# A change to a kernel

A Trainium2 kernel in Tile. Each change is traced through the code before it is run; then its result is given, and at the end why.

## The inputs

From the reference program:

~~~python
D_MODEL = 1024
BATCH = 1
SEQ = 512
DEPTH = 1
MLA_HEADS = 8
MLA_Q_LORA = 256
MLA_KV_LORA = 128
MLA_NOPE = 64
MLA_ROPE = 32
MLA_V = 64
MLA_QK = MLA_NOPE + MLA_ROPE
MLA_WIDTH = MLA_HEADS * MLA_V
ROPE_THETA = 10000.0
FOX_HEADS = 8
FOX_HEAD_DIM = 64
FOX_WIDTH = FOX_HEADS * FOX_HEAD_DIM
Q_BLOCK = 128
IN_SPLIT_SIZES = (MLA_Q_LORA, MLA_KV_LORA, MLA_ROPE, FOX_WIDTH, FOX_WIDTH, FOX_WIDTH, FOX_HEADS, D_MODEL, D_MODEL)
IN_COLS = MLA_Q_LORA + MLA_KV_LORA + MLA_ROPE + 3 * FOX_WIDTH + FOX_HEADS + 2 * D_MODEL
N_EXPERTS = 64
N_GROUPS = 8
TOPK_GROUPS = 4
TOP_K = 6
D_EXPERT = 256
D_SHARED = 256
ROUTED_SCALE = 2.5
EXPERT_BLOCK = 128
N_MOD = 6
NORM_EPS = 1e-6
NEG_INF = -1e30
kernel_name = 'adaln_mla_fox_gated_hybrid_moe'
_drawn_inputs = setup_inputs
def setup_inputs(seed: int = 0) -> dict:
    key = jax.random.key(seed)
    ks = jax.random.split(key, 25)
    L, D, E = DEPTH, D_MODEL, N_EXPERTS
    def gain(k, shape):
        return 1.0 + 0.02 * jax.random.normal(k, shape, jnp.float32)
    offset = jax.random.randint(ks[2], (BATCH, 1), 0, 1024, dtype=jnp.int32)
    return {
        'x': jax.random.normal(ks[0], (BATCH, SEQ, D), jnp.float32),
        'c': jax.random.normal(ks[1], (BATCH, D), jnp.float32),
        'positions': jnp.arange(SEQ, dtype=jnp.int32)[None, :] + offset,
        'w_mod': dense_init(ks[3], (L, D, N_MOD * D), D, 0.5),
        'b_mod': 0.02 * jax.random.normal(ks[4], (L, N_MOD * D), jnp.float32),
        'g_mix_norm': gain(ks[5], (L, D)),
        'w_in': dense_init(ks[6], (L, D, IN_COLS), D),
        'b_forget': 1.0 + 3.0 * jax.random.uniform(ks[7], (L, FOX_HEADS), jnp.float32),
        'g_q_lat': gain(ks[8], (L, MLA_Q_LORA)),
        'w_q_up': dense_init(ks[9], (L, MLA_Q_LORA, MLA_HEADS * MLA_QK), MLA_Q_LORA),
        'g_kv_lat': gain(ks[10], (L, MLA_KV_LORA)),
        'w_kv_up': dense_init(ks[11], (L, MLA_KV_LORA, MLA_HEADS * (MLA_NOPE + MLA_V)), MLA_KV_LORA),
        'w_o_mla': dense_init(ks[12], (L, MLA_WIDTH, D), MLA_WIDTH),
        'w_o_fox': dense_init(ks[13], (L, FOX_WIDTH, D), FOX_WIDTH),
        'w_out': dense_init(ks[14], (L, D, D), D),
        'g_ffn_norm': gain(ks[15], (L, D)),
        'w_router': dense_init(ks[16], (L, D, E), D),
        'b_router': 0.01 * jax.random.normal(ks[17], (L, E), jnp.float32),
        'w_exp_gate': dense_init(ks[18], (L, E, D, D_EXPERT), D),
        'w_exp_up': dense_init(ks[19], (L, E, D, D_EXPERT), D),
        'w_exp_down': dense_init(ks[20], (L, E, D_EXPERT, D), D_EXPERT),
        'w_sh_gate': dense_init(ks[21], (L, D, D_SHARED), D),
        'w_sh_up': dense_init(ks[22], (L, D, D_SHARED), D),
        'w_sh_down': dense_init(ks[23], (L, D_SHARED, D), D_SHARED),
        'g_final': gain(ks[24], (D,)),
    }
def setup_inputs(seed=0):
    import zlib
    import numpy as np
    out = dict(_drawn_inputs(seed))
    spreads = {}
    factors = {'g_mix_norm': 3.602,
     'g_q_lat': 8.0,
     'g_kv_lat': 7.517,
     'g_final': 8.437,
     'g_ffn_norm': 2.889}
    for name, (base, spread) in spreads.items():
        noise = np.random.default_rng([zlib.crc32(name.encode()), seed]).standard_normal(out[name].shape)
        drawn = base * np.exp(spread * noise) if base else spread * noise
        out[name] = __import__('jax').numpy.asarray(drawn.astype(out[name].dtype))
    for name, factor in factors.items():
        out[name] = (out[name] * factor).astype(out[name].dtype)
    return out
~~~

## The kernel

This version passes the check below. Parts that the changes do not touch are left out, as marked.

~~~python
import math
from contextlib import ExitStack
import numpy as np
import concourse.bass as bass
import concourse.tile as tile
from concourse import mybir
from concourse.bass import ds
F32 = mybir.dt.float32
F32R = mybir.dt.float32r
BF = mybir.dt.bfloat16
I32 = mybir.dt.int32
I16 = mybir.dt.int16
# ... lines 13 to 15 left out
AX = mybir.AxisListType
PSUM = bass.MemoryType.PSUM
DRAM = bass.MemoryType.DRAM
D = 1024
S = 512
NT = S // 128
KD = D // 128
EPS = 1e-6
NEG = -1e30
MAGIC = 12582912.0
MAN, WB, LASTM = ["DVE", "Pool", "Activation"], 1, 1
WARM = 11, 26, 10
# ... lines 28 to 35 stand in the diff
HOLD = 0
HREST = (1, 2, 3)
FOL = 1
SEQ = (((2, 3), ()), ((3, 3), ["n0"]), ((2, 2), ()), ((3, 2), ["s0", "n1", "r0"]), ((2, 1), ()), ((3, 1), ["s1", "p0", "r1"]),
# ... lines 40 to 47 stand in the diff
UNITS = [3] * E0 + [4] + [3] * 10 + [2] * 41 + [1] * 8
def make_layout():
    small = [r for r in range(E0, 64) if UNITS[r] == 1]
    big = [r for r in range(E0, 64) if UNITS[r] > 2]
    mid = [r for r in range(E0, 64) if UNITS[r] == 2]
    head = [r for e in range(E0) for r in (e, small.pop(0))]
    spread = []
    for group in (big, mid):
        spread += [((i + 0.5) / len(group), r) for i, r in enumerate(group)]
    ranks = head + [r for _, r in sorted(spread)] + small
    layout, at = [], 0
    for r in ranks:
        pieces, left = [], UNITS[r]
        while left:
            n = min(left, 4 - at % 4)
            pieces.append((at // 4, at % 4, n, UNITS[r] - left))
            at, left = at + n, left - n
        layout.append((r, pieces))
    assert at % 4 == 0
    return layout, at // 4
LAYOUT, TILES = make_layout()
def two_pi_parts():
    rest, parts = 2.0 * math.pi, []
    for _ in range(3):
        e = math.floor(math.log2(rest)) - 7
        q = math.floor(rest / 2.0 ** e) * 2.0 ** e
        parts.append(q)
        rest -= q
    return parts + [rest]
def build(ctx, tc, a, out, dbg=None):
    nc = tc.nc
    V, A, G, PE, SP = nc.vector, nc.scalar, nc.gpsimd, nc.tensor, nc.sync
# ... lines 80 to 83 left out
    def pool(name, bufs=1, stack=ctx, **kw):
        if kw.get("space") is not DRAM:
            kw["reuse_waits"] = "tile"
        return stack.enter_context(tc.tile_pool(name=name, bufs=bufs, **kw))
    const = pool("const")
    dram = pool("dram", space=DRAM)
    ident = const.tile([128, 128], F32, name="ident")
    G.memset(ident, 1.0)
    G.affine_select(ident, ident, [[1, 128]], ALU.is_equal, 0.0, base=0, channel_multiplier=-1)
    ones = const.tile([128, 128], F32, name="ones")
    G.memset(ones, 1.0)
    mh = const.tile([128, 4], F32, name="mh")
    G.memset(mh, -0.5)
    modd = dram.tile([6 * D], F32, name="modd")
# ... lines 98 to 101 left out
    V.tensor_copy(identb, ident)
    tri = gp.tile([128, 128], BF, name="tri")
    G.memset(tri, 0.0)
    G.affine_select(tri, tri, [[-1, 128]], ALU.is_ge, NEG, base=0, channel_multiplier=1)
    gates = [[gp.tile([128, S], F32, name=f"gate{j}{b}") for b in range(KD)] for j in range(2)]
    p1 = ExitStack()
    hpool = pool("hpool", stack=p1, side="right")
# ... lines 109 to 111 left out
    wpool = pool("wpool", 2, stack=p1, side="right")
    ps = ExitStack()
    mm_p = pool("mm_p", 3, stack=ps, space=PSUM)
# ... lines 115 to 118 left out
    def warm(n):
        for _ in range(n):
            PE.matmul(idle[:, 0:128], ident, ident, start=True, stop=True)
    warm(WARM[0])
    def mm3(o, l, r, start, stop):
        PE.matmul(o, l[0], r[0], start=start, stop=False)
        PE.matmul(o, l[1], r[0], start=False, stop=False)
        return PE.matmul(o, l[0], r[1], start=False, stop=stop)
# ... lines 127 to 137 left out
    def up_weights():
# ... lines 139 to 142 left out
        for k in range(2):
            nH = lambda t: t[:, k, 0:4].rearrange("p a (b c) -> p (a b) c", c=64)
            rH = lambda t: t[:, k, 4:6].rearrange("p a (b c) -> p (a b) c", c=32)
            s0 = lambda t: t[:, k, 6:8].rearrange("p a (b c) -> p (a b) c", c=32)[:, :, 0:16]
            s1 = lambda t: t[:, k, 6:8].rearrange("p a (b c) -> p (a b) c", c=32)[:, :, 16:32]
            for sel, src in ((nH, wq[:, k, :, 0:64]), (rH, wq[:, k, :, 64:96]),
                             (s0, wq[:, k, :, 80:96]), (s1, wq[:, k, :, 64:80])):
# ... lines 150 to 158 left out
    def rope_tables():
        ropec = const.tile([128, 2], F32, name="ropec")
        SP.dma_start(ropec, a["rope_c"])
        SP.dma_start(posi.bitcast(I32), bass.AP(tensor=a["positions"].tensor, offset=a["positions"].offset,
                                                ap=[[0, 128], [1, S]]))
        V.tensor_copy(ang, posi.bitcast(I32))
# ... lines 165 to 167 left out
        V.tensor_scalar(cosT, cosT, MAGIC, None, op0=ALU.subtract)
        for n, c in enumerate(two_pi_parts()):
# ... lines 170 to 173 left out
        A.activation(sinT, ang, AF.Sin, scale=ropec[:, 1:2])
        A.activation(cosT, ang, AF.Sin, scale=0.5)
# ... lines 176 to 179 left out
    with ExitStack() as st:
# ... lines 181 to 183 left out
        vec = px.tile([24, 128], F32, name="vec", tag="mk", bufs=2)
        SP.dma_start(vec[0:16], a["b_mod"][:, 0:2 * D].rearrange("o (r c) -> (o r) c", c=128))
        SP.dma_start(vec[16:24], a["g_mix_norm"].rearrange("o (r c) -> (o r) c", c=128))
        x = px.tile([128, NT, D], F32, name="x")
# ... lines 188 to 190 left out
        def load_k(k):
            w = px.tile([128, 8, 256], F32, name="wm", bufs=3)
            SP.dma_start(w[:, :, 0:128], wmv[:, :, k * 128:(k + 1) * 128])
            SP.dma_start(w[:, :, 128:256], wmv[:, :, D + k * 128:D + (k + 1) * 128])
# ... lines 195 to 205 left out
        A.activation(ce, crow, AF.Exp, scale=-1.0)
        V.tensor_scalar(ce, ce, 1.0, None, op0=ALU.add)
# ... lines 208 to 218 left out
        heads = [mm_p.tile([128, S], F32, name=f"hd{j}", tag="mm") for j in range(3)]
# ... lines 220 to 238 left out
        def hidden_k(k):
            if k:
                shift_k(k)
            tp = tr_p.tile([128, S], F32, name="tp", tag="tr")
# ... lines 243 to 299 left out
    def w_chunk(c0, n=256):
# ... lines 301 to 377 left out
        for _ in range(n):
# ... lines 379 to 467 left out
    V.tensor_scalar(fg[fr], rf[fr], bf[fr], None, op0=ALU.add)
    A.activation(fe[fr], fg[fr], AF.Abs)
    A.activation(fe[fr], fe[fr], AF.Exp, scale=-1.0)
    A.activation(fe[fr], fe[fr], AF.Ln, bias=1.0)
    V.tensor_scalar(fg[fr], fg[fr], 0.0, None, op0=ALU.min)
# ... lines 473 to 492 left out
    def attention(logits, v, oH, oL, att):
        for b in range(4):
            PT = {}
            for h in (2 * b, 2 * b + 1):
# ... lines 497 to 510 left out
                for j in range(NT):
                    tp = tr_p.tile([128, S], F32, name="tp", tag="tr")
# ... lines 513 to 532 left out
    steps = mod_steps()
    dump("omH", f(omH))
    for n, _ in enumerate(gate_iter):
# ... lines 536 to 538 left out
        for _ in range(MODS):
# ... lines 540 to 566 left out
    for b in range(4):
# ... lines 568 to 573 left out
        tp = tr_p.tile([128, S], F32, name="tp", tag="tr")
# ... lines 575 to 577 left out
    for _ in steps:
        pass
    dump("vf", vf)
    p1.close()
    wegv, weuv, wedv = a["w_exp_gate"][0], a["w_exp_up"][0], a["w_exp_down"][0]
    late = []
    def push():
        if late:
            late.pop(0)()
    def load_gu(slot, e, parts=1):
        gu = slots[slot][0].tile([128, 2, KD, 256], F32, name="gu", tag=f"gu{slot}")
        for k in range(0, KD, KD // parts):
            for j, src in enumerate((wegv, weuv)):
# ... lines 591 to 593 left out
    def load_dn(slot, e):
        dn = slots[slot][1].tile([128, 2, D], F32, name="dn", tag=f"dn{slot}")
        SP.dma_start(dn, wedv[e].rearrange("o (p j) n -> (o p) j n", j=2))
        return dn
    def load_expert(slot, e, parts=1, now=True):
        gu = slots[slot][0].tile([128, 2, KD, 256], F32, name="gu", tag=f"gu{slot}")
        dn = slots[slot][1].tile([128, 2, D], F32, name="dn", tag=f"dn{slot}")
        if e is None:
            for j, n in enumerate(("w_sh_gate", "w_sh_up")):
# ... lines 603 to 606 left out
        for k in range(0, KD, KD // parts):
            for j, src in enumerate((wegv, weuv)):
                v = src[e].rearrange("o (p k) f -> (o p) k f", k=KD)
                moves.append((gu[:, j, k:k + KD // parts], v[:, k:k + KD // parts]))
        moves.append((dn, wedv[e].rearrange("o (p j) n -> (o p) j n", j=2)))
        for to, src in moves:
            if now:
                SP.dma_start(to, src)
            else:
                late.append(lambda to=to, src=src: SP.dma_start(to, src))
        return gu, dn
    WT, fixed = {}, [q for q, (rank, _) in enumerate(LAYOUT) if rank < E0]
# ... lines 619 to 638 left out
    gfe = wo.tile([128, D], F32, name="gfe", bufs=1)
    SP.dma_start(gfe, bass.AP(tensor=modd.tensor, offset=modd.offset + 5 * D, ap=[[0, 128], [1, D]]))
# ... lines 641 to 646 left out
    def branch(wo, j, b, oH, oL):
        if (j, b) not in raw:
            branch_raw(wo, j, b)
        wH, wL = parts.pop((j, b), None) or branch_split(wo, j, b)
        o = mm_p.tile([128, S], F32, name="o", tag="mm")
        for k in range(4):
            mm3(o, (wH[:, k], wL[:, k]), (oH[:, k], oL[:, k]), k == 0, k == 3)
        V.scalar_tensor_tensor(gates[j][b], gates[j][b], 1.0, o, op0=ALU.add, op1=ALU.mult)
# ... lines 655 to 665 left out
    slots.append([pool("wpd", 1, side="right")] * 2)
# ... lines 667 to 684 left out
    slots.append([wpc, wpb])
# ... lines 686 to 690 left out
    for b in range(KD):
        if b in PUSH:
            push()
        if b in SPL:
            chunks.append(out_split(len(chunks)))
# ... lines 696 to 698 left out
        for j, (H, L) in enumerate(mg):
# ... lines 700 to 704 left out
    NE, STRIDE, FAR = 64, 640, 1 << 20
    keep = pool("keep")
    acc = keep.tile([128, NT, D], F32, name="acc")
    gfb = gmb = keep.tile([128, D], F32, name="gmb")
    ab2 = keep.tile([128, 2, KD], F32, name="ab2")
    hs = keep.tile([128, 2, S], F32, name="hs")
    tb = keep.tile([128, TILES + 1, 2], I32, name="tb")
    h2d = dram.tile([S, D], F32, name="h2d")
    nst = ExitStack()
    np_ = pool("np", 1, stack=nst)
    rt = pool("rt", 1, stack=nst)
    h2T = np_.tile([128, KD, S], F32, name="h2T")
    st2 = np_.tile([128, 2, NT], F32, name="st2")
    bc = lambda ap, n=D: bass.AP(tensor=ap.tensor, offset=ap.offset, ap=[[0, 128], [1, n]])
    wr = rt.tile([128, KD, NE], F32, name="wr")
    brow = rt.tile([128, NE], F32, name="brow")
    iota_e = rt.tile([128, NE], F32, name="iota_e")
    G.iota(iota_e, pattern=[[1, NE]], base=0, channel_multiplier=0, allow_small_or_imprecise_dtypes=True)
    low8 = rt.tile([128, 8, 8], I32, name="low8")
    G.memset(low8, 1)
    G.affine_select(low8, low8, [[1, 8], [-1, 8]], ALU.is_gt, 0, base=0, channel_multiplier=0)
    onesb = rt.tile([128, 128], BF, name="onesb")
    G.memset(onesb, 1.0)
    before = rt.tile([128, 128], BF, name="before")
    G.affine_select(before, onesb, [[1, 128]], ALU.is_gt, 0.0, base=0, channel_multiplier=-1)
    ecol = rt.tile([128, 1], F32, name="ecol")
    G.iota(ecol, pattern=[[0, 1]], base=0, channel_multiplier=1, allow_small_or_imprecise_dtypes=True)
    tokid = rt.tile([128, NT], I32, name="tokid")
    G.iota(tokid, pattern=[[128, NT]], base=0, channel_multiplier=1)
    pays = [rt.tile([128, 6, 2], I32, name=f"pay{i}") for i in range(NT)]
    for i in range(NT):
        G.tensor_copy(pays[i][:, :, 0], tokid[:, i:i + 1].to_broadcast([128, 6]))
    pairs = rt.tile([128, NE], F32, name="pairs")
# ... lines 738 to 744 stand in the diff
    np2 = pool("np2", 1, stack=nst)
    SP.dma_start(gmb, bc(modd[2 * D:3 * D]))
    for _ in range(PUSH2[0]):
        push()
    for i in range(2):
        SP.dma_start(acc[:, i], xr[:, i])
    for c in (2, 3):
        for _ in range(PUSH2[c - 1]):
            push()
        if c > 2:
            out_raw(c)
        chunks.append(out_split(c))
    for _ in range(PUSH2[3]):
        push()
    while late:
        push()
    SP.dma_start(ab2[:, 0], modd[4 * D:5 * D].rearrange("(p k) -> p k", k=KD))
    SP.dma_start(ab2[:, 1], modd[3 * D:4 * D].rearrange("(p k) -> p k", k=KD))
    for i in range(2, NT):
        SP.dma_start(acc[:, i], xr[:, i])
    for q in range(5):
# ... lines 766 to 772 stand in the diff
    def out_proj(i, c, W):
        t = slice(i % 2 * 128, i % 2 * 128 + 128)
        mH, mL = mg[i // 2]
        n = slice(c * 256, c * 256 + 256)
        o = mm_p.tile([128, S], F32, name="o", tag="mm")
        for k in range(KD):
            last[0] = mm3(o[:, :256], (mH[:, k, t], mL[:, k, t]), (W[0][:, k], W[1][:, k]), k == 0, k == KD - 1)
        tt = np2.tile([128, 256], F32, name="tt")
        V.tensor_tensor(tt, o[:, :256], gmb[:, n], ALU.mult)
        (G if i < 2 else V).tensor_tensor(acc[:, i, n], acc[:, i, n], tt, ALU.add)
    def modulate(eng, out, src, k):
        if eng is A:
            A.activation(out, src, AF.Identity, bias=ab2[:, 1, k:k + 1], scale=ab2[:, 0, k:k + 1])
        else:
            V.tensor_scalar(out, src, ab2[:, 0, k:k + 1], ab2[:, 1, k:k + 1], op0=ALU.mult, op1=ALU.add)
    def norm2(i):
        t = slice(i * 128, (i + 1) * 128)
        h2p = np2.tile([128, KD, 128], F32, name="h2p", bufs=2)
        A.activation(h2p.rearrange("p k f -> p (k f)"), acc[:, i], AF.Square, accum_out=st2[:, 0, i:i + 1])
        V.tensor_scalar(st2[:, 0, i:i + 1], st2[:, 0, i:i + 1], 1.0 / D, EPS, op0=ALU.mult, op1=ALU.add)
        pows[i] = G.tensor_tensor(st2[:, 1, i:i + 1], st2[:, 0, i:i + 1], mh[:, 0:1], ALU.pow)
        V.tensor_scalar(h2p.rearrange("p k f -> p f k"), acc[:, i].rearrange("p (f k) -> p f k", k=KD),
                        st2[:, 1, i:i + 1], None, op0=ALU.mult)
        SP.dma_start(h2d[t], h2p.rearrange("p k f -> p (k f)"))
        for g in range(2):
            tp = tr_p.tile([128, S], F32, name="tp", tag="tr")
            for k in range(4):
                PE.transpose(tp[:, k * 128:(k + 1) * 128], h2p[:, g * 4 + k], ident)
# ... lines 801 to 807 stand in the diff
        for k in range(KD):
            g = slice(k % 2 * NE, k % 2 * NE + NE)
            PE.matmul(lg[g, :128], wr[:, k], h2T[:, k, t], start=(k < 2), stop=(k >= KD - 2))
        lgT = rt.tile([128, 128], F32, name="lgT")
        A.copy(lgT, lg[:, :128])
        lg = mm_p.tile([128, S], F32, name="lg", tag="mm")
        PE.matmul(lg[:, :NE], lgT, pairs, start=True, stop=True)
        sc = rt.tile([128, NE], F32, name="sc", bufs=2)
        A.activation(sc, lg[:, :NE], AF.Exp, scale=-1.0)
        scores[i] = sc
    def route(i):
        sc = scores.pop(i)
        V.tensor_scalar(sc, sc, 1.0, None, op0=ALU.add)
        V.reciprocal(sc, sc)
        ch = r_([128, 8, 8], F32, "ch")
        V.tensor_tensor(ch, sc.rearrange("p (g e) -> p g e", e=8), brow.rearrange("p (g e) -> p g e", e=8), ALU.add)
        g8 = r_([128, 8, 8], F32, "g8")
        for g in range(8):
            V.max(g8[:, g], ch[:, g])
        gs = r_([128, 8], F32, "gs")
        V.tensor_tensor(gs, g8[:, :, 0], g8[:, :, 1], ALU.add)
        ga, gb = gs[:, :, None].to_broadcast([128, 8, 8]), gs[:, None, :].to_broadcast([128, 8, 8])
        ahead = r_([128, 8, 8], F32, "ahead")
        even = r_([128, 8, 8], F32, "even")
# ... lines 832 to 834 left out
        gr = r_([128, 8], F32, "gr")
        V.tensor_reduce(gr, ahead, AX.X, ALU.add)
        kept = r_([128, 8], I32, "kept")
        V.tensor_scalar(kept, gr, float(4) - 0.5, None, op0=ALU.is_lt)
        chm = rt.tile([128, 8, 8], F32, name="chm")
        (V if CHM else G).memset(chm, NEG)
        V.copy_predicated(chm, kept[:, :, None].to_broadcast([128, 8, 8]), ch)
        m8 = r_([128, 8], F32, "m8")
        ix = r_([128, 8], U32, "ix")
# ... lines 844 to 850 stand in the diff
                        ixf[:, 0:6, None].to_broadcast([128, 6, NE]), ALU.is_equal)
        with nc.allow_low_precision(reason="zeros and ones"):
            V.tensor_reduce(sel[:, i], oh.rearrange("p j e -> p e j"), AX.X, ALU.add)
        ohs = r_([128, 6, NE], F32, "ohs")
        V.tensor_tensor(ohs, oh, sc[:, None, :].to_broadcast([128, 6, NE]), ALU.mult)
        g6 = r_([128, 2, 6], F32, "g6")
        V.tensor_reduce(g6[:, 0], ohs, AX.X, ALU.add)
        gsum = r_([128, 2], F32, "gsum")
        V.tensor_reduce(gsum[:, 0:1], g6[:, 0], AX.X, ALU.add)
        V.reciprocal(gsum[:, 1:2], gsum[:, 0:1])
        pay = pays[i]
        V.tensor_scalar(f(pay[:, :, 1]), g6[:, 0], gsum[:, 1:2], 2.5, op0=ALU.mult, op1=ALU.mult)
        picks[i] = oh, ixf, pay
    def place(i):
        oh, ixf, pay = picks.pop(i)
        pos = mm_p.tile([128, S], F32, name="pos", tag="mm")
        for q in range(i):
            m = PE.matmul(pos[:, :NE], onesb, sel[:, q], start=(q == 0), stop=False)
            if q == 0 and FOL:
                follow(m, last[0])
        m = PE.matmul(pos[:, :NE], before, sel[:, i], start=(i == 0), stop=True)
# ... lines 872 to 883 stand in the diff
            d = G.indirect_dma_start(out=table, out_offset=bass.IndirectOffsetOnAxis(ap=adr[:, j:j + 1], axis=0),
                                     in_=pay[:, j], in_offset=None)
            if i in PW:
                follow(d, pows[PW[i]])
            for e in scat:
                tc.declare_no_dep(d.ins, e.ins, reason="every entry has its own row")
            scat.append(d)
    wsg, wsd = shared
    def shared_in(g, blocks=range(2)):
        t = slice(g * 256, g * 256 + 256)
        for b in blocks:
            og = s_p.tile([128, S], F32, name="og", tag="s")
            ou = s_p.tile([128, S], F32, name="ou", tag="s")
            for j, o in ((0, og), (1, ou)):
                for k in range(KD):
                    m = PE.matmul(o[:, :256], wsg[:, j, k, b * 128:(b + 1) * 128], h2T[:, k, t],
# ... lines 900 to 915 stand in the diff
        for i in range(2):
            out_proj(i, c, chunks[c])
    for c in (1, 0):
        out_raw(c)
        chunks[c] = out_split(c)
    WT[fixed[2]] = load_expert(3, slice(2, 3))
    for (i, c), todo in SEQ:
        out_proj(i, c, chunks[c])
        for fn, j in todo:
            {"n": norm2, "s": score, "c": scatter, "r": route, "p": place, "h": lambda j: shared_in(j // 2, [j % 2])}[fn](j)
    SP.dma_start(gfb, bc(modd[5 * D:6 * D]))
    WT[fixed[3]] = load_expert(4, slice(3, 4))
    krow = rt.tile([128, NE], F32, name="krow")
    V.tensor_scalar(krow, iota_e, -1.0, float(NE - 1), op0=ALU.mult, op1=ALU.add)
    V.tensor_scalar(krow[:, 0:E0], krow[:, 0:E0], 1e6, None, op0=ALU.add)
    kcol = rt.tile([128, 1], F32, name="kcol")
    G.tensor_scalar(kcol, ecol, -1.0, float(NE - 1), op0=ALU.mult, op1=ALU.add)
    G.tensor_scalar(kcol[0:E0], kcol[0:E0], 1e6, None, op0=ALU.add)
    cr = mm_p.tile([128, S], F32, name="cr", tag="mm")
    cc = mm_p.tile([128, S], F32, name="cc", tag="mm")
    for i in range(NT):
        PE.matmul(cr[:, :NE], onesb, sel[:, i], start=(i == 0), stop=(i == NT - 1))
    for i in range(NT):
        PE.matmul(cc[0:NE, 0:1], sel[:, i], onesb[:, 0:1], start=(i == 0), stop=(i == NT - 1))
    cnt = rt.tile([NE, 4], F32, name="cnt")
    rowk = rt.tile([128, NE], F32, name="rowk")
    V.scalar_tensor_tensor(rowk, cr[:, :NE], float(NE), krow, op0=ALU.mult, op1=ALU.add)
    V.tensor_copy(cnt[:, 0:1], cc[0:NE, 0:1])
    V.scalar_tensor_tensor(cnt[:, 1:2], cnt[:, 0:1], float(NE), kcol[0:NE], op0=ALU.mult, op1=ALU.add)
    cmpk = rt.tile([NE, NE], F32, name="cmpk")
    V.scalar_tensor_tensor(cmpk, rowk[0:NE], cnt[:, 1:2], ones[0:NE, 0:NE], op0=ALU.is_gt, op1=ALU.mult,
                           accum_out=cnt[:, 2:3])
    ohr = rt.tile([NE, NE], F32, name="ohr")
    V.tensor_scalar(ohr, iota_e[0:NE], cnt[:, 2:3], None, op0=ALU.is_equal)
    pm = mm_p.tile([128, S], F32, name="pm", tag="mm")
    PE.matmul(pm[0:1, :NE], ecol[0:NE], ohr, start=True, stop=True)
# ... lines 952 to 957 stand in the diff
    for r in range(1, NE):
        step = 32.0 * (UNITS[r - 1] - UNITS[r])
        if step:
            V.tensor_scalar(ovr[:, 7:8], cnt[:, 2:3], r - 0.5, step, op0=ALU.is_lt, op1=ALU.mult)
            V.tensor_tensor(ovr[:, 0:1], ovr[:, 0:1], ovr[:, 7:8], ALU.add)
    V.tensor_tensor(ovr[:, 1:2], cnt[:, 0:1], ovr[:, 0:1], ALU.subtract)
    V.tensor_scalar(ov2[:, 0, 0:4], iota_e[0:NE, 0:4], 128.0, None, op0=ALU.mult)
    V.scalar_tensor_tensor(ov2[:, 1, 0:4], ov2[:, 0, 0:4], ovr[:, 1:2], ones[0:NE, 0:4], op0=ALU.is_lt,
                           op1=ALU.mult, accum_out=ovr[:, 2:3])
    nbb = rt.tile([NE, 1], BF, name="nbb")
    V.tensor_copy(nbb, ovr[:, 2:3])
    ob = mm_p.tile([128, S], F32, name="ob", tag="mm")
# ... lines 970 to 972 left out
    V.tensor_scalar(ov2[:, 0], iota_e[0:NE], ovr[:, 3:4], None, op0=ALU.is_ge)
    V.scalar_tensor_tensor(ov2[:, 0], iota_e[0:NE], ovr[:, 4:5], ov2[:, 0], op0=ALU.is_lt, op1=ALU.mult)
    V.scalar_tensor_tensor(ovr[:, 5:6], ecol[0:NE], float(STRIDE), ovr[:, 0:1], op0=ALU.mult, op1=ALU.add)
    V.scalar_tensor_tensor(ovr[:, 5:6], ovr[:, 3:4], -128.0, ovr[:, 5:6], op0=ALU.mult, op1=ALU.add)
    V.tensor_scalar(ov2[:, 1], iota_e[0:NE], 128.0, ovr[:, 5:6], op0=ALU.mult, op1=ALU.add)
    V.tensor_tensor(ov2[:, 1], ov2[:, 1], ov2[:, 0], ALU.mult)
    om = mm_p.tile([128, S], F32, name="om", tag="mm")
    PE.matmul(om[0:1, 0:NE], ecol[0:NE], ov2[:, 0], start=True, stop=True)
    om2 = mm_p.tile([128, S], F32, name="om2", tag="mm")
    PE.matmul(om2[0:1, 0:NE], ones[0:NE, 0:1], ov2[:, 1], start=True, stop=True)
    om3 = mm_p.tile([128, S], F32, name="om3", tag="mm")
    PE.matmul(om3[0:1, 0:1], ones[0:NE, 0:1], ovr[:, 2:3], start=True, stop=True)
    over = keep.tile([1, 2, NE], I32, name="over")
    nover = keep.tile([1, 1], I32, name="nover")
# ... lines 987 to 992 stand in the diff
    dump("h2T", h2T)
    dump("sched", sched)
    if dbg and "table" in dbg:
        SP.dma_start(dbg["table"], table)
    nst.close()
# ... lines 998 to 1016 stand in the diff
    def get_expert(q):
        if q not in WT:
            rank = LAYOUT[q][0]
            e = ds(SP.value_load(sched[0:1, 0, rank:rank + 1], min_val=0, max_val=NE - 1), 1)
            where[q] = free.pop(0)
            WT[q] = [load_gu(where[q], e, 2 if q == NE - 1 else 1), None]
            late.append((q, e))
            while len(late) > DLAG and late[0][0] not in tail:
                next_dn()
        return WT[q]
    def next_dn():
# ... lines 1028 to 1044 stand in the diff
        return work.tile([128, KD, 128], F32, name="xT")
    def first(groups, xT, ks=range(KD), gu=None):
        if gu is None:
            gu = mo_p.tile([128, S], F32, name="gu", tag="gu", bufs=GUB)
        for part in groups:
            for k in ks:
                for lo, n, (w, _) in part:
                    last[0] = PE.matmul(gu[lo:lo + n], xT[:, k, lo:lo + n], w[:, :, k], start=(k == 0),
                                        stop=(k == KD - 1))
        return gu,
    def hide(gu):
        hid = work.tile([128, 256], F32, name="hid")
        A.activation(hid, gu[:, 0:256], AF.Silu)
        V.tensor_tensor(hid, hid, gu[:, 256:512], ALU.mult)
        return hid
    def turn_hidden(hid):
        tp = mo_p.tile([128, S], F32, name="tp", tag="ht", bufs=1)
        hv = hid.rearrange("p (f j) -> p j f", j=2)
        for j in range(2):
            PE.transpose(tp[:, j * 128:(j + 1) * 128], hv[:, j], ident)
        hT = work.tile([128, 2, 128], F32, name="hT")
        A.copy(hT, tp[:, 0:256].rearrange("p (j t) -> p j t", j=2))
        return hT
    def spread(tokf):
        oht = work.tile([128, S], F32R, name="oht", bufs=2)
        V.tensor_scalar(oht, iota_t, tokf, None, op0=ALU.is_equal)
        yH = work.tile([128, D], F32R, name="yH", bufs=2)
        yL = work.tile([128, D], F32R, name="yL", bufs=2)
        return oht, yH, yL
    def expert_out(n, T, ents, hT, state, wide=512):
        _, yH, yL = state
        c = slice(n * 512, n * 512 + 512)
        y = mo_p.tile([128, S], F32, name="y", tag="y")
        for j in range(2):
            for lo, m, (_, w) in ents:
                last[0] = PE.matmul(y[lo:lo + m], hT[:, j, lo:lo + m], w[:, j, c], start=(j == 0), stop=(j == 1))
        ys = work.tile([128, S], F32, name="ys")
        blocks = [slice(b, b + wide) for b in range(0, 512, wide)]
        for b in blocks:
            V.scalar_tensor_tensor(ys[:, b], y[:, b], f(tb[:, T, 1:2]), gfb[:, c][:, b], op0=ALU.mult, op1=ALU.mult)
        return [split(yH[:, c][:, b], yL[:, c][:, b], ys[:, b], A, V) for b in blocks]
    def tile_work(T, ents, xT, tokf, middle=(), hidden=None):
        hid = hidden or hide(*first([ents], xT))
        for fn in middle[:1]:
            fn()
        hT = turn_hidden(hid)
        for fn in middle[1:2]:
            fn()
        while any(w[1] is None for _, _, w in ents):
            next_dn()
        state = spread(tokf)
        for n in range(2):
            expert_out(n, T, ents, hT, state)
            for fn in middle[2 + n:3 + n]:
                fn()
        return state
    def combine(state, rows=range(NT), tags=(("cb", 1), ("y", 2), ("y", 2)), cols=(slice(0, 512), slice(512, 1024))):
        at = 0
        for c in cols:
            for i in rows:
                tag, bufs = tags[at % len(tags)]
                at += 1
                o = mo_p.tile([128, S], F32, name="o", tag=tag, bufs=bufs)
                for q, (oht, yH, yL) in enumerate(state):
                    m = PE.matmul(o, oht[:, i * 128:(i + 1) * 128], yH[:, c], start=(q == 0), stop=False)
# ... lines 1110 to 1118 stand in the diff
                    if q not in seen:
# ... lines 1120 to 1132 stand in the diff
    for step, q in ((t[0], int(t[1])) for t in ENTRY.split()):
        if step == "s":
            load_slots(q)
        elif step == "f":
            toks[q] = fetch(q, xg[q])
        elif step == "e":
            where[q], rank = free.pop(0), LAYOUT[q][0]
            e = ds(SP.value_load(sched[0:1, 0, rank:rank + 1], min_val=0, max_val=NE - 1), 1)
            gu = slots[where[q]][0].tile([128, 2, KD, 256], F32, name="gu", tag=f"gu{where[q]}")
            WT[q] = [gu, None]
            entry[q] = gu, e
        elif step in "gu":
            gu, e = entry[q]
            j = "gu".index(step)
            SP.dma_start(gu[:, j], (wegv, weuv)[j][e].rearrange("o (p k) f -> (o p) k f", k=KD))
# ... lines 1148 to 1153 stand in the diff
        turn(xg[T % 3], todo[T][1], parts)
        if parts[-1] == 1 and T + 3 < TILES:
            toks[T + 3] = fetch(T + 3, xg[T % 3])
    todo = {}
# ... lines 1158 to 1168 stand in the diff
        ents, xT = todo.pop(T)
        pair = []
        if T % 2 == 0:
            pair, full = full, []
        ahead, more = T + 1 < TILES - 1, T + 2 < TILES
        if ahead:
            gu, = first([todo[T + 1][0]], todo[T + 1][1], range(KS))
        box = []
        def rest():
            if ahead:
                first([todo[T + 1][0]], todo[T + 1][1], range(KS, KD), gu)
                box.append(hide(gu))
            if more:
                turn_next(T + 2, (0,))
            if pair:
                combine(pair)
        middle = lambda: None, rest, lambda: more and turn_next(T + 2, (1,))
        full.append(tile_work(T, ents, xT, toks.pop(T), middle, hidden=hidden))
        hidden = box.pop() if box else None
        if T == TILES - 4:
            SP.dma_start(gfin[0:1], a["g_final"].rearrange("(o n) -> o n", o=1))
            for c in halves:
                o = mo_p.tile([128, S], F32, name="gfo", tag="y")
                PE.matmul(o, ones[0:1, 0:128], gfin[0:1, c], start=True, stop=True)
                A.copy(gfin[:, c], o)
    combine(full)
    T = TILES - 1
    ents, xT = todo.pop(T)
    late_dn = []
    for q, e in late:
        WT[q][1] = slots[where[q]][1].tile([128, 2, D], F32, name="dn", tag=f"dn{where[q]}")
        late_dn.append((WT[q][1], wedv[e].rearrange("o (p j) n -> (o p) j n", j=2)))
    for c in halves:
        for to, src in late_dn:
            SP.dma_start(to[:, :, c], src[:, :, c])
    order.__exit__(None, None, None)
    fs = work.tile([128, 2, NT], F32, name="fs")
    outr = out[0].rearrange("(i p) d -> p i d", p=128)
    groups = [ents[i:i + TG] for i in range(0, len(ents), TG)]
    hid = hide(*first(groups, xT))
    sums = []
    def seed(n):
        for _ in range(n):
            i = len(sums)
            tag, bufs = (("tr", 2), ("tr", 2), ("cb", 1), ("gu", GUB))[i]
            sums.append(mo_p.tile([128, S], F32, name="fo", tag=tag, bufs=bufs))
            follow(PE.matmul(sums[i], ident, acc[:, i, halves[1]], start=True, stop=False), last[0])
    seed(SE[0])
# ... lines 1217 to 1223 stand in the diff
    def square(i, n, src):
        return A.activation(outs[i][:, halves[n]], src, AF.Square, scale=1.0 / 32.0, accum_out=fs[:, n, i:i + 1])
    for i in range(NT):
        if i == NB:
            lows = expert_out(1, T, ents, hT, state, WIDE)
        m, d = combine([state], [i], ((("ht", 1), ("gu", GUB), ("ht", 1), ("y", 2))[i],), halves[:1])
        if i < NB:
            square(i, 0, acc[:, i, halves[0]])
        else:
            follow(m, last[0])
            follow(d, lows[-1])
    oht, yH, yL = state
    for i in range(NT):
        t, c = slice(i * 128, (i + 1) * 128), halves[1]
        PE.matmul(sums[i], oht[:, t], yH[:, c], start=False, stop=False)
        PE.matmul(sums[i], oht[:, t], yL[:, c], start=False, stop=True)
        if i >= NB:
# ... lines 1241 to 1244 left out
    for i in range(NT):
        for n in NORD:
# ... lines 1247 to 1250 left out
    for i in range(NT):
        follow(A.copy(acc[:, i, halves[1]], sums[i]), sq)
    def finish_more(state):
        ys = [xg[(TILES - 1) % 3], xg[(TILES - 2) % 3]]
        ys += [work.tile([128, D], F32, name="yo", tag=tag, bufs=n) for tag, n in (("xT", 1), ("yH", 2))]
        def scale(i):
            A.activation(ys[i], acc[:, i], AF.Square, accum_out=fs[:, 0, i:i + 1])
            G.tensor_scalar(fs[:, 0, i:i + 1], fs[:, 0, i:i + 1], 1.0 / D, EPS, op0=ALU.mult, op1=ALU.add)
            G.tensor_tensor(fs[:, 1, i:i + 1], fs[:, 0, i:i + 1], mh[:, 0:1], ALU.pow)
        def store(i):
            V.scalar_tensor_tensor(ys[i], acc[:, i], fs[:, 1, i:i + 1], gfin, op0=ALU.mult, op1=ALU.mult)
            SP.dma_start(outr[:, i], ys[i])
        for i in range(NT):
            combine(state, [i])
            scale(i)
# ... lines 1266 to 1270 left out
    with tc.For_i(0, n_over, 1) as b:
        o = SP.value_load(over[0:1, 1, ds(b, 1)], min_val=0, max_val=NE * STRIDE - 128)
        SP.dma_start(tb[:, TILES], table[ds(o, 128)])
        e = SP.value_load(over[0:1, 0, ds(b, 1)], min_val=0, max_val=NE - 1)
        ents = [(0, 128, load_expert(free[0], ds(e, 1)))]
        tokf = fetch(TILES, xg[(TILES - 1) % 3])
        xT = new_xT()
        turn(xg[(TILES - 1) % 3], xT)
        finish_more([tile_work(TILES, ents, xT, tokf)])
# ... lines 1280 to 1287 left out
def make(arrays, dbg=None):
# ... lines 1289 to 1293 left out
    out = nc.dram_tensor("out_0_dram", (1, S, D), F32, kind="ExternalOutput").ap()
# ... lines 1295 to 1306 left out
~~~

## The check

Each version is built for the chip and then run in the instruction-level simulator with its race detector on. The run must end, and the outputs must be finite and agree with the reference within bounds. A version can fail by a data race, a semaphore race, a deadlock, NaN or inf, wrong values, a read of memory that it has not written, or a refusal by the build. The simulator fills memory that was never written with NaN and refuses most reads of bytes that still belong to an earlier tile. Tile gives a tile its slot at its first write; tiles of one tag take their slots in the order in which the code first writes them, while other ready work may be reordered; a deadlock over slots is found when the kernel is built. The race detector takes semaphore waits and drains, with what follows from them, as order. Queue order serves between TensorE's matmuls and transposes, except in the row-tile case below; on another engine it does not order a compute instruction's write after an earlier compute instruction's read, whatever the distance. It also counts as data races, when nothing orders them, two engines on one PSUM bank and 32-partition quadrant, reads included; two matmuls from different row tiles of one tiling mode into one bank and quadrant; and two Pool instructions in which different Q7 cores both read or both write the same 16 partitions, the cores being counted from each operand's start partition. A wait on an engine's compute instruction covers its earlier compute instructions. Most reads of SBUF or PSUM bytes last written under another tensor's name are refused, padding included.

## Change 1, to the kernel above

~~~diff
--- before.py
+++ after.py
@@ -28,8 +28,8 @@
 FILL = (3, 3, 4, 2, 2, 1)
 SEEDED, LAG = 2, 2
 GUB, KS, DLAG = 2, 4, 2
-TG, NB, WIDE, NORD = 2, 2, 256, (0, 1)
-SE = 1, 0, 3
+TG, NB, WIDE, NORD = 2, 1, 256, (0, 1)
+SE = 2, 1, 1
 PUSH, PUSH2 = (0, 1, 4), (0, 0, 2, 1)
 EARLY = 1
 SPL = (4, 7)
@@ -40,8 +40,8 @@
        ((2, 0), ()), ((3, 0), ["n2", "n3", "c0", "p1", "s2", "s3", "c1", "r2", "p2", "c2", "r3", "h0", "p3", "c3"]))
 SEQ = [(p, [(t[0], int(t[1])) for t in todo]) for p, todo in SEQ]
 PW = {0: 3, 1: 3}
-CHM, SOB, SOC = 0, 2, 2
-ENTRY = "e1 g1 s0 s1 f0 u1 s2 s3 f1 s4 s5 s6 s7 s8 d1 e3 g3 u3"
+CHM, SOC = 0, 1
+ENTRY = "e1 g1 u1 f0 s2 d1 s3 f1 s4 s5 s6 s7 s8 e3 g3 u3"
 BYACT, HALVES = 1, 2
 MODS, GST, MODE = 2, 8, ["vvvvvvvv"] * 4
 E0 = 4
@@ -738,7 +738,7 @@
     G.tensor_tensor(pairs, ident[:, 0:NE], ident[:, NE:2 * NE], ALU.add)
     sel = rt.tile([128, NT, NE], BF, name="sel")
     table = dram.tile([NE * STRIDE, 2], I32, name="table")
-    empty = rt.tile([128, 64, 2], I32, name="empty")
+    empty = rt.tile([128, 64, 2], I32, name="empty", tag="lgT")
     G.memset(empty[:, :, 0], FAR)
     G.memset(empty[:, :, 1], 0)
     scat = []
@@ -766,7 +766,7 @@
         SP.dma_start(table.rearrange("(p q r) c -> q p r c", p=128, q=5)[q], empty)
     SP.dma_start(brow, bc(a["b_router"][0], NE))
     SP.dma_start(wr, a["w_router"][0].rearrange("(p k) e -> p k e", k=KD))
-    last = [None]
+    last = [None, None]
     def follow(second, first):
         tc.add_manual_dep(second.ins, first.ins.name, mybir.DependencyInfo(
             mybir.DependencyClass.NoSync, mybir.DependencyReason.DATA), reason="the order on the engine")
@@ -801,7 +801,7 @@
             for k in range(4):
                 modulate(V if i > 2 and k % 2 else A, h2T[:, g * 4 + k, t], tp[:, k * 128:(k + 1) * 128], g * 4 + k)
     r_ = lambda shape, dt, name: rt.tile(shape, dt, name=name)
-    scores, picks, places, pows = {}, {}, {}, {}
+    scores, picks, places, pows, chosen = {}, {}, {}, {}, []
     def score(i):
         t = slice(i * 128, (i + 1) * 128)
         lg = mm_p.tile([128, S], F32, name="lg", tag="mm")
@@ -844,7 +844,7 @@
         chf = chm.rearrange("p g e -> p (g e)")
         V.max(m8, chf)
         V.max_index(ix, m8, chf)
-        ixf = rt.tile([128, 8], F32, name="ixf", bufs=2)
+        ixf = rt.tile([128, 8], F32, name=f"ixf{i}")
         V.tensor_copy(ixf, ix)
         oh = rt.tile([128, 6, NE], BF, name="oh", bufs=2)
         V.tensor_tensor(oh, iota_e[:, None, :].to_broadcast([128, 6, NE]),
@@ -872,12 +872,13 @@
         if FOL:
             follow(m, last[0])
         ohs = r_([128, 6, NE], F32, "ohs")
-        g6 = r_([128, 2, 6], F32, "g6b")
+        at = rt.tile([128, 6], F32, name=f"at{i}")
         V.tensor_tensor(ohs, oh, pos[:, None, :NE].to_broadcast([128, 6, NE]), ALU.mult)
-        V.tensor_reduce(g6[:, 1], ohs, AX.X, ALU.add)
+        V.tensor_reduce(at, ohs, AX.X, ALU.add)
         adr = rt.tile([128, 6], I32, name=f"adr{i}")
-        V.scalar_tensor_tensor(adr, ixf[:, 0:6], float(STRIDE), g6[:, 1], op0=ALU.mult, op1=ALU.add)
+        V.scalar_tensor_tensor(adr, ixf[:, 0:6], float(STRIDE), at, op0=ALU.mult, op1=ALU.add)
         places[i] = adr, pay
+        chosen.append((ixf, at, pay))
     def scatter(i):
         adr, pay = places.pop(i)
         for j in range(6):
@@ -900,16 +901,17 @@
                                   start=(k == 0), stop=(k == KD - 1))
                     if k == 0 and g == 0 and 2 * b + j >= HOLD:
                         follow(m, last[0])
-            A.activation(hs[:, b, t], og[:, :256], AF.Tanh, scale=0.5)
+            last[1] = A.activation(hs[:, b, t], og[:, :256], AF.Tanh, scale=0.5)
             V.scalar_tensor_tensor(hs[:, b, t], hs[:, b, t], 1.0, og[:, :256], op0=ALU.add, op1=ALU.mult)
             V.scalar_tensor_tensor(hs[:, b, t], hs[:, b, t], 0.5, ou[:, :256], op0=ALU.mult, op1=ALU.mult)
-    def shared_out(rows):
-        for i in rows:
-            for n in range(2):
+    def shared_out(blocks):
+        for i, n in blocks:
+            if 1:
                 o = mo_p.tile([128, S], F32, name="so", tag="y")
                 for b in range(2):
-                    PE.matmul(o, hs[:, b, i * 128:(i + 1) * 128], wsd[:, b, n * 512:(n + 1) * 512],
-                              start=(b == 0), stop=(b == 1))
+                    m = PE.matmul(o, hs[:, b, i * 128:(i + 1) * 128], wsd[:, b, n * 512:(n + 1) * 512],
+                                  start=(b == 0), stop=(b == 1))
+                    follow(m, turned[0])
                 c = slice(n * 512, n * 512 + 512)
                 V.tensor_tensor(acc[:, i, c], acc[:, i, c], o, ALU.add)
     for c in range(4):
@@ -952,6 +954,48 @@
     sched = keep.tile([1, 2, NE], I32, name="sched")
     V.tensor_copy(sched[:, 0], pm[0:1, :NE])
     V.tensor_scalar(sched[:, 1], pm[0:1, :NE], float(STRIDE), None, op0=ALU.mult)
+    first_pieces = [(rank, u, n, r) for rank, pieces in LAYOUT for T, u, n, r in pieces if T == 0]
+    holds = np2.tile([128, 8, 128], F32, name="h2p", bufs=2)
+    steps = holds[:, NT]
+    small = holds[:, NT + 1]
+    V.tensor_scalar(steps[:, 0:NE], iota_e, 1.0, None, op0=ALU.add)
+    V.tensor_scalar(steps[:, NE:128], iota_e, 1.0 + NE, None, op0=ALU.add)
+    tokv = small[:, 0:NT]
+    V.tensor_copy(tokv, tokid)
+    V.tensor_scalar(tokv, tokv, -float(FAR), None, op0=ALU.add)
+    who, gcol = [], []
+    for j, (rank, u, n, r) in enumerate(first_pieces):
+        if rank < E0:
+            who.append(float(rank))
+        else:
+            ep = mm_p.tile([128, S], F32, name="ep", tag="mm")
+            PE.matmul(ep[:, 0:1], ecol[0:NE].to_broadcast([NE, 128]), ohr[:, rank:rank + 1], start=True, stop=True)
+            who.append(small[:, 8 + j:9 + j])
+            V.tensor_copy(who[-1], ep[:, 0:1])
+        for i, (ixf, at, pay) in enumerate(chosen):
+            pc = small[:, 16 + j * NT + i:17 + j * NT + i]
+            p1 = small[:, 64 + i * 6:70 + i * 6]
+            if j == 0:
+                V.tensor_scalar(p1, at, 1.0, None, op0=ALU.add)
+            V.scalar_tensor_tensor(small[:, 96:102], ixf[:, 0:6], who[j], p1, op0=ALU.is_equal, op1=ALU.mult,
+                                   accum_out=pc)
+            V.tensor_scalar(holds[:, i, u * 32:(u + n) * 32], steps[:, r * 32:(r + n) * 32], pc, None,
+                            op0=ALU.is_equal)
+    tk = mm_p.tile([128, S], F32, name="tk", tag="mm")
+    for i in range(NT)[::-1]:
+        PE.matmul(tk[:, 0:1], holds[:, i], tokv[:, i:i + 1], start=(i == NT - 1), stop=(i == 0))
+    V.tensor_scalar(tb[:, 0, 0:1], tk[:, 0:1], float(FAR), None, op0=ALU.add)
+    def first_gates():
+        gt = mm_p.tile([128, S], F32, name="gt", tag="mm")
+        for j, (rank, u, n, r) in enumerate(first_pieces):
+            for i, (ixf, at, pay) in enumerate(chosen):
+                gc = small[:, 32 + j * NT + i:33 + j * NT + i]
+                V.scalar_tensor_tensor(small[:, 104:110], ixf[:, 0:6], who[j], f(pay[:, :, 1]), op0=ALU.is_equal,
+                                       op1=ALU.mult, accum_out=gc)
+                for v in range(u, u + n):
+                    PE.matmul(gt[v * 32:v * 32 + 32, 0:1], holds[:, i, v * 32:v * 32 + 32], gc, start=(i == 0),
+                              stop=(i == NT - 1))
+        V.tensor_copy(f(tb[:, 0, 1:2]), gt[:, 0:1])
     ovr = rt.tile([NE, 8], F32, name="ovr")
     ov2 = rt.tile([NE, 2, NE], F32, name="ov2")
     G.memset(ovr[:, 0:1], 32.0 * UNITS[-1])
@@ -987,6 +1031,7 @@
     V.tensor_copy(over[:, 0], om[0:1, :NE])
     V.tensor_copy(over[:, 1], om2[0:1, :NE])
     V.tensor_copy(nover, om3[0:1, 0:1])
+    first_gates()
     for j in HREST:
         shared_in(j // 2, [j % 2])
     dump("x2", acc)
@@ -998,19 +1043,28 @@
     ps.close()
     work = pool("work")
     mo_p = pool("mo_p", 2, space=PSUM)
-    xg = [work.tile([128, D], F32, name=f"xg{j}") for j in range(2)] + [hs.rearrange("p b t -> p (b t)")]
+    for name, w, dt, n in (("yH", D, F32R, 2), ("yL", D, F32R, 2), ("oht", S, F32R, 2), ("ys", S, F32, 1),
+                           ("iota_t", S, I16, 1), ("hid", 256, F32, 1), ("hT", 256, F32, 1), ("tokf", 1, F32, 6),
+                           ("xT", D, F32, 1)):
+        work.tile([128, w], dt, name=name, bufs=n)
+    xg = [work.tile([128, D], F32, name=f"xg{j}") for j in (1, 0)][::-1] + [hs.rearrange("p b t -> p (b t)")]
     for j in range(2):
-        G.memset(xg[j], 0.0)
+        m = A.mul(xg[j].rearrange("p (k t) -> p k t", t=128), ones[:, None, :].to_broadcast([128, KD, 128]), 0.0)
+        if j == 0:
+            follow(last[1], m)
     iota_t = work.tile([128, S], I16, name="iota_t")
-    G.iota(iota_t, pattern=[[1, S]], base=0, channel_multiplier=0)
     where, free, entry = dict(zip(fixed, (2, 1, 3, 4))), [5, 0], {}
     order = tc.manual_schedule(engines={mybir.EngineType.SP})
     order.__enter__()
     def load_slots(q):
         rank, pieces = LAYOUT[q]
+        if all(T == 0 for T, *_ in pieces):
+            return
         o = rank * STRIDE if rank < E0 else SP.value_load(sched[0:1, 1, rank:rank + 1], min_val=0,
                                                           max_val=(NE - 1) * STRIDE)
         for T, u, n, r in pieces:
+            if T == 0:
+                continue
             src = table[o + r * 32:o + (r + n) * 32] if rank < E0 else table[ds(o + r * 32, n * 32)]
             SP.dma_start(tb[u * 32:(u + n) * 32, T], src)
     tail = [q for q, (_, pieces) in enumerate(LAYOUT) if pieces[-1][0] == TILES - 1]
@@ -1028,17 +1082,19 @@
         q, e = late.pop(0)
         WT[q][1] = load_dn(where[q], e)
     def fetch(T, x):
-        G.indirect_dma_start(out=x, out_offset=None, in_=h2d,
+        last[0] = G.indirect_dma_start(out=x, out_offset=None, in_=h2d,
                              in_offset=bass.IndirectOffsetOnAxis(ap=tb[:, T, 0:1], axis=0),
                              bounds_check=S - 1, oob_is_err=False)
         tokf = work.tile([128, 1], F32, name="tokf", bufs=6)
-        G.tensor_copy(tokf, tb[:, T, 0:1])
+        follow(G.tensor_copy(tokf, tb[:, T, 0:1]), last[0])
         return tokf
+    turned = [None]
     def turn(x, xT, parts=range(2)):
         for g in parts:
             tp = mo_p.tile([128, S], F32, name="tp", tag="tr")
             for k in range(4):
-                PE.transpose(tp[:, k * 128:(k + 1) * 128], x[:, (g * 4 + k) * 128:(g * 4 + k + 1) * 128], ident)
+                turned[0] = PE.transpose(tp[:, k * 128:(k + 1) * 128], x[:, (g * 4 + k) * 128:(g * 4 + k + 1) * 128],
+                                         ident)
             for k in range(4):
                 modulate(V if g else A, xT[:, g * 4 + k], tp[:, k * 128:(k + 1) * 128], g * 4 + k)
     def new_xT():
@@ -1110,9 +1166,9 @@
                     PE.matmul(o, oht[:, i * 128:(i + 1) * 128], yL[:, c], start=False, stop=(q == len(state) - 1))
                 d = V.tensor_tensor(acc[:, i, c], acc[:, i, c], o, ALU.add)
         return m, d
-    AHEAD, seen = 9, set()
+    AHEAD, seen = 5, set()
     def tile_ents(T):
-        ents = []
+        ents, more = [], []
         for q, (rank, pieces) in enumerate(LAYOUT):
             for t, u, n, r in pieces:
                 if t == T:
@@ -1120,13 +1176,15 @@
                         seen.add(q)
                         if q:
                             free.append(where[q - 1])
-                        if q + AHEAD < NE:
-                            load_slots(q + AHEAD)
+                        more.append(q + AHEAD)
                     w = get_expert(q)
                     while n:
                         m = 2 if u % 2 == 0 and n >= 2 else 1
                         ents.append((u * 32, m * 32, w))
                         u, n = u + m, n - m
+        for q in more:
+            if q < NE:
+                load_slots(q)
         return ents
     assert not late
     toks = {}
@@ -1148,6 +1206,7 @@
         elif step == "d":
             WT[q][1] = load_dn(where[q], entry[q][1])
     late.append((3, entry[3][1]))
+    follow(G.iota(iota_t, pattern=[[1, S]], base=0, channel_multiplier=0), last[0])
     def turn_next(T, parts):
         if parts[0] == 0:
             todo[T] = tile_ents(T), new_xT()
@@ -1158,11 +1217,11 @@
     full = []
     halves = [slice(0, 512), slice(512, 1024)]
     gfin = xg[(TILES - 3) % 3]
-    shared_out(range(SOB))
+    blocks = [(i, n) for i in range(NT) for n in range(2)]
     turn_next(0, (0, 1))
-    shared_out(range(SOB, SOC))
+    shared_out(blocks[:SOC])
     hidden = hide(*first([todo[0][0]], todo[0][1]))
-    shared_out(range(SOC, NT))
+    shared_out(blocks[SOC:])
     toks[2] = fetch(2, xg[2])
     turn_next(1, (0, 1))
     for T in range(TILES - 1):
@@ -1217,7 +1276,7 @@
     hT = turn_hidden(hid)
     state = spread(toks.pop(T))
     seed(SE[1])
-    expert_out(0, T, ents, hT, state)
+    expert_out(0, T, ents, hT, state, WIDE)
     seed(SE[2])
     outs = [xg[T % 3], xg[(T - 1) % 3]]
     outs += [work.tile([128, D], F32, name="yo", tag=tag, bufs=n) for tag, n in (("xT", 1), ("yH", 2))]
~~~

### Trace

1. The hunks in order.
- Constants: `TG, NB`, `SE = 2, 1, 1`, `SOC = 1`, and a new `ENTRY` without `s0` and `s1`.
- `empty` moves to tag `lgT` in `rt`.
- `last` gets a second element and `chosen` is added.
- `ixf{i}` and `at{i}` become one tile per token tile. `chosen` collects them with `pay`.
- `shared_in` records its Tanh, and `shared_out` goes by (i, n) blocks ordered behind `turned[0]`.
- A new block computes `tb[:, 0]` on chip through a third `h2p` tile (`holds`) and `mm_p` tiles `ep`, `tk`, `gt`.
- `work` tiles are pre-declared, and the `xg` zeroing moves to ScalarE.
- `load_slots` skips pieces of tile 0.
- `fetch` orders its copy behind its gather, and `turn` records transposes.
- `AHEAD` goes from 9 to 5, and `tile_ents` loads slots after its loop.
- `iota_t` is written later, the `shared_out` calls are recut, and `expert_out(0, ...)` takes `WIDE`.

2. `empty` on tag `lgT`: [128, 64, 2] I32 is 512 bytes, and `lgT` [128, 128] F32 is 512 bytes. Could `lgT` overwrite `empty` too early? The five `SP.dma_start(table..., empty)` stand before any `score`, so the slot's release waits for those DMAs. They need only the two memsets, so no cycle forms.

3. Layout by hand. `UNITS` is four 3s, one 4, ten 3s, forty-one 2s and eight 1s: 12+4+30+82+8 = 136 units, 34 tiles. The head is ranks 0, 56, 1, 57, 2, 58, 3, 59, so q0..q7 fill tiles 0..3 with 3+1 units each. `first_pieces` is (0, 0, 3, 0) and (56, 3, 1, 0).

4. Is `holds` fully written before it is read? Piece 0 writes columns 0..95 and piece 1 writes 96..127, for i = 0..3. `steps` is 1..128. In `small`, `tokv` is 0..3, `who` uses 9, `pc` 16..23, `gc` 32..39, `p1` 64..87, scratch 96..101 and 104..109. None overlap, and each is written before its read. The tile matches `h2p` [128, 8, 128] with `bufs=2`, and both earlier users end with `norm2`. This is clean.

5. Values of `tb[:, 0, 0]`: each slot sums at most one `tok - 2^20`, and adding `FAR` restores the token. An empty slot gives `FAR`, as the table did. `ep` is `ecol` times the one-hot column, the expert's number on 128 rows. The value is right.

6. `gt` has several accumulation groups in one bank. Each goes to its own 32-partition quadrant v = 0..3, with `start` at i == 0. The Trainium skill's PSUM page says that `first_mm` clears the bank only on the quadrants written, so groups in different quadrants are independent. All have 128 contraction rows, so there is one row tile. The copy writes all 128 gates, and empty slots get 0.

7. Zeroing `xg`: `A.mul` of the broadcast `ones` by 0.0 gives zeros in [128, 8, 128] and is legal on ScalarE. The gathers then depend on that tile write. `follow(last[1], m)` puts the last Tanh after the first zeroing, both on ScalarE. Does that make a cycle? `xg` does not read `hs`, but whether its slot overlaps bytes held by the closed pools depends on pool placement, partly left out. The swapped order and the pre-declared tiles look like steering of that placement; no printed line shows a cycle.

8. Slot loads for tile 0 are gone: `load_slots` returns for q0 and q1, whose pieces all have T == 0. `f0` reads `tb[:, 0, 0:1]`, written by VectorE. `f1` stands after `s2` and `s3`, which fill tile 1 (q2, q3). The entry loads end at q8.

9. Does `AHEAD = 5` keep every slot load ahead of its fetch? The fetch is in `turn_next(T, ...)`: `if parts[-1] == 1 and T + 3 < TILES: toks[T + 3] = fetch(T + 3, xg[T % 3])`. Loads come from ENTRY (q2..q8) and from `tile_ents(T)` as `q + AHEAD` for newly seen q.
- First trip, `turn_next(0, (0, 1))`: q0, q1 seen, so `load_slots(5)` and `load_slots(6)` are repeated. `fetch(3)` needs q6 and q7, both loaded by ENTRY. This closes.
- `toks[2] = fetch(2, xg[2])` needs q4 and q5, also loaded.
- Second trip, `turn_next(1, (0, 1))`: q2, q3 seen, so q7 and q8 are repeated. Then `fetch(4)` reads `tb[:, 4, 0:1]` on all 128 partitions.

10. Who is in tile 4? The `spread` keys for mid ranks are 0.5/41 = 0.0122 and 1.5/41 = 0.0366; the first big rank has 0.5/11 = 0.0455. So q8 and q9 are both 2-unit ranks. q8 has units 16..17 and q9 has 18..19: tile 4 is q8 on partitions 0..63 and q9 on 64..127. The highest q loaded at `fetch(4)` is 8. `load_slots(9)` is called only when q4 is first seen, in `tile_ents(2)`, which runs in `turn_next(2, (0,))` inside the main loop, after this fetch. With the old value 9, seeing q3 loaded q12, so tile 4 was covered.

11. Could anything else write `tb[64:128, 4]`? `tb` is made by `keep.tile` and no printed line clears it. The new block writes only column 0, and the overflow loop only `tb[:, TILES]`. The gather therefore takes 64 row indices from unwritten bytes, and `tokf` copies the same bytes. Tile derives dependences from code order, so the later `load_slots(9)` becomes a write after that read; it cannot supply it.

12. The other end: tile 33 is q60..q63. Counting back from unit 132, q59 and q58 take 128..131, q57 takes 125..127, q56 takes 123..124. Tile 30 (units 120..123) ends at q56, so loads reach q61 at `fetch(33)`, and q62 and q63 are missing. The shortfall is not confined to tile 4.

13. Remaining places. `seed` totals 1+0+3 before and 2+1+1 now, both 4, indexing the same four tags; whether the third one's `gu` slot is free depends only on `hide` having read it, which precedes. `shared_out` covers 8 blocks once, and its `follow` is PE to PE. `follow` in `fetch` is Pool to Pool, in code order. `iota_t` is written before its first reader `spread`.

14. Weighing: the block of steps 3 to 6 holds up. The unwritten rows of `tb[:, 4]` are read on every schedule, since program order fixes the dependence. The forecast is a refused read of memory never written, at `fetch(4)`, before any output exists; the possible placement concern of step 7 ranks far below it.

Verdict before the run: it reads memory that it has not written, or goes out of bounds (chance of passing: 4 in 100).

### Result

The version read memory that it had not written, or went out of bounds.

~~~text
RuntimeError: Attempt to read data for sbuf tensor tb_3452 (id: 496) accessed memory that's potentially conflicting with
  - gate13_89 (line 106, 
~~~

## Trying a fix

Steps 9 to 12 found this. The refused read of `tb_3452`, id 496, fits rows 64 to 127 of `tb[:, 4]`, which q9 never filled before `fetch(4)`. `gate13_89`, with its line 106, is likely the earlier owner of those bytes; the message is cut there. `AHEAD = 5` set it off; step 12's end of the layout needs 7.

~~~diff
--- before.py
+++ after.py
@@ -1167,5 +1167,5 @@
                 d = V.tensor_tensor(acc[:, i, c], acc[:, i, c], o, ALU.add)
         return m, d
-    AHEAD, seen = 5, set()
+    AHEAD, seen = 7, set()
     def tile_ents(T):
         ents, more = [], []
~~~

Starts of two-unit experts lie at least two units apart, so three tiles bring at most six new ones; `fetch(4)` needs six, from q3 to q9. `fetch(33)` needs seven, from q56 to q63. Seven covers both, and `s2` to `s8` cover the start. Only q7 and q8 are loaded twice, before their fetches. No space is added. The remaining risk is a second fault hidden behind this read, in the on-chip first tile or in the recut tail. Chance of passing: 84 in 100.

The patched version passed the check.

The run confirms that seven experts of lead fill every row of `tb` before its gather, at both ends; the patched version was not run on a chip. The patch cures the fault and keeps the rest of the change. It gives up two experts of the shortening from 9 to 5, and it still loads q7 and q8 twice. The run passed all hunks together and tested none of them alone.

## Why change 1 failed

The deciding rule is the check's refusal of bytes last written under another tensor's name; the code gives the missing write. Before the change, `AHEAD = 9` made q0 bring q9 and q3 bring q12, right after the q8 at which ENTRY ends. By the code a chip would be harmed too (not run): the gather takes stale row numbers and `tokf` copies stale token numbers, so entries go wrong, among them those of q9, rank 16, and by step 12 those of q62 and q63.

The trace in hindsight. Steps 9 to 12 hold, recounts of the layout included.
Step 13 is false in "the third one's `gu` slot": the third seed takes `("cb", 1)`, the fourth takes `("gu", GUB)`.
Step 7 left placement open because of left-out lines. The patched version keeps those lines and passes, so in the check the placement and the order of the last Tanh cause no deadlock and no refused read. The on-chip `tb[:, 0]` block of steps 3 to 6 passed with it.
Step 1 miscounts in "a third `h2p` tile": `norm2` runs four times in `SEQ`, each time with its own `h2p` tile, so `holds` is the fifth tile of that tag, over two slots. Step 4 carries the same miscount in "both earlier users", since there are four; its conclusion does not depend on it.

To carry over. When a prefetch distance or the initial list of loads shrinks, list the pieces each consumer needs and compare them with the highest piece loaded before that consumer in code order, on every trip, the first and the last included.
